# A change to a kernel

A Trainium2 kernel in Tile. Each change is traced through the code before it is run; then its result is given, and at the end why.

## The inputs

From the reference program:

~~~python
D_MODEL = 1024
BATCH = 1
SEQ = 1024
DEPTH = 1
HEAD_DIM = 64
ROT_DIM = HEAD_DIM // 4
ROPE_THETA = 500000.0
NSA_HEADS = 8
NSA_KV_GROUPS = 2
NSA_HPG = NSA_HEADS // NSA_KV_GROUPS
CMP_BLOCK = 32
CMP_STRIDE = 16
CMP_HIDDEN = 256
SLC_BLOCK = 64
SLC_TOPK = 16
WINDOW = 512
NSA_QBLOCK = 64
FORCED_SCORE = 1e4
HGRN_HEADS = 4
HGRN_DK = 64
HGRN_DV = 64
HGRN_CHUNK = 64
MEM_HEADS = 4
MEM_TOKENS = 256
NSA_WIDTH = NSA_HEADS * HEAD_DIM
NSA_KV_WIDTH = NSA_KV_GROUPS * HEAD_DIM
HGRN_WIDTH = HGRN_HEADS * HGRN_DK
MEM_WIDTH = MEM_HEADS * HEAD_DIM
MIX_WIDTH = NSA_WIDTH + HGRN_WIDTH + MEM_WIDTH
IN_SIZES = (NSA_WIDTH, NSA_KV_WIDTH, NSA_KV_WIDTH, NSA_KV_WIDTH, NSA_KV_WIDTH, NSA_KV_WIDTH, NSA_KV_WIDTH,
            3 * NSA_HEADS, HGRN_WIDTH, HGRN_WIDTH, HGRN_WIDTH, HGRN_WIDTH, MEM_WIDTH)
IN_WIDTH = sum(IN_SIZES)
D_FF = 2816
EPS = 1e-6
MASK_VALUE = -1e30
kernel_name = "hybrid_nsa_hgrn2_memory_macaron"
~~~

The reference program's inputs, by name, type and shape:

~~~text
x: float32 [1, 1024, 1024]
mem: float32 [1, 256, 1024]
ffn1_norm: float32 [1, 1024]
ffn1_w_gate: float32 [1, 1024, 2816]
ffn1_w_up: float32 [1, 1024, 2816]
ffn1_w_down: float32 [1, 2816, 1024]
mix_norm: float32 [1, 1024]
w_in: float32 [1, 1024, 2584]
w_out: float32 [1, 1024, 1024]
nsa_q_norm: float32 [1, 64]
nsa_k_norm: float32 [1, 64]
cmp_pos_k: float32 [1, 32, 64]
cmp_w1_k: float32 [1, 2048, 256]
cmp_w2_k: float32 [1, 256, 64]
cmp_pos_v: float32 [1, 32, 64]
cmp_w1_v: float32 [1, 2048, 256]
cmp_w2_v: float32 [1, 256, 64]
nsa_out_norm: float32 [1, 512]
hgrn_lb_logits: float32 [2, 256]
hgrn_out_norm: float32 [1, 256]
mem_norm: float32 [1, 1024]
mem_w_k: float32 [1, 1024, 256]
mem_w_v: float32 [1, 1024, 256]
mem_q_norm: float32 [1, 64]
mem_k_norm: float32 [1, 64]
mem_out_norm: float32 [1, 256]
ffn2_norm: float32 [1, 1024]
ffn2_w_gate: float32 [1, 1024, 2816]
ffn2_w_up: float32 [1, 1024, 2816]
ffn2_w_down: float32 [1, 2816, 1024]
~~~

## The kernel

This version passes the check below. Parts that the changes do not touch are left out, as marked.

~~~python
import numpy as np
from contextlib import ExitStack
from itertools import islice
import concourse.bacc as _bacc
import concourse.bass as bass
import concourse.tile as tile
from concourse import mybir
from concourse.bass_utils import run_bass_kernel_spmd
from concourse.masks import make_identity
F32 = mybir.dt.float32
F32R = mybir.dt.float32r
BF = mybir.dt.bfloat16
# ... lines 13 to 17 left out
S, D, FF, M = 1024, 1024, 2816, 256
NT, KT, NF = S // 128, D // 128, FF // 128
DH = 64
# ... lines 21 to 26 left out
PLACES = {1: range(0, 4), 2: range(4, 8), 5: range(16, 20), 6: range(20, 24), 7: range(24, 28), 3: range(8, 12),
# ... lines 28 to 31 left out
def pipe(jobs):
    live = []
    for job in jobs:
        c = next(job, 0) or 0
        for g in list(live):
            r = next(g, live)
            if r is live:
                live.remove(g)
            else:
                c += r or 0
        live.append(job)
        yield c
    while live:
        c = 0
        for g in list(live):
            r = next(g, live)
            if r is live:
                live.remove(g)
            else:
                c += r or 0
        yield c
def run(gen):
    for _ in gen:
        pass
def merge(a, ta, b, tb):
# ... lines 57 to 59 left out
    while la or lb:
        if la and (not lb or ca / ta <= cb / tb):
            r = next(ga, None)
# ... lines 63 to 67 left out
        else:
            r = next(gb, None)
# ... lines 70 to 74 left out
class Layer:
    def __init__(self, ctx, tc, a):
        self.ctx, self.tc, self.nc, self.a = ctx, tc, tc.nc, a
        nc = self.nc
        self.cp = ctx.enter_context(tc.tile_pool(name="const", bufs=1))
        self.xp = ctx.enter_context(tc.tile_pool(name="xT", bufs=1))
        self.ident = self.cp.tile([128, 128], F32, name="ident")
        make_identity(nc, self.ident)
        self.mhalf = self.cp.tile([128, 8], F32, name="mhalf")
        nc.vector.memset(self.mhalf, -0.5)
        self.ones = self.cp.tile([128, 1], F32, name="ones")
        nc.vector.memset(self.ones, 1.0)
        self.btag = "bank"
        self.xT = [self.xp.tile([128, 2, KT, 512], F32R, name=f"xT{c}") for c in range(2)]
    def pool(self, name, side=None):
        return self.tc.tile_pool(name=name, bufs=1, side=side, reuse_waits="tile")
    def psum(self, name):
        return self.tc.tile_pool(name=name, bufs=1, space=PSUM, reuse_waits="tile")
    def bank(self, name="bank", tag=None, bufs=None):
        return self.ps.tile([128, 512], F32, name=name, tag=tag or self.btag, bufs=bufs or self.nb)
# ... lines 95 to 101 left out
    def pcopy(self, dst, src):
        self.nc.gpsimd.tensor_scalar(dst, src, 1.0, 1.0, op0=ALU.mult, op1=ALU.mult)
    def hilo(self, hi, lo, src, c=None, los=None):
        if c is None:
            self.nc.scalar.activation(hi, src, AF.Copy)
            (los or self.nc.vector).tensor_sub(lo, src, hi)
        else:
            self.nc.scalar.activation(hi, src, AF.Copy, scale=c)
            self.nc.vector.scalar_tensor_tensor(lo, src, c, hi, op0=ALU.mult, op1=ALU.subtract)
    def rcol(self, i):
        return self.rc[i // 4][:, i % 4:i % 4 + 1]
    def mm3(self, out, lhs, rhs, first, last):
        mm = self.nc.tensor.matmul
        mm(out, lhs(0), rhs(0), start=first, stop=False)
        mm(out, lhs(0), rhs(1), start=False, stop=False)
        mm(out, lhs(1), rhs(0), start=False, stop=last)
    def gains(self, p, nm):
# ... lines 119 to 141 stand in the diff
        return r
    def rms_row(self, b, r):
        for j in range(r.shape[1]):
            self.nc.tensor.transpose(b[:, j * 128:(j + 1) * 128], r[:, j:j + 1].to_broadcast([128, 128]), self.ident)
    def rms(self, out, acc, n, keep=None):
        r = self.rms_col(self.cp, self.bank("rc"), acc, n)
        if keep is not None:
            keep.append(r)
        yield 0.8
        b = self.bank("rr")
        self.rms_row(b, r)
        self.nc.scalar.activation(out, b, AF.Copy)
# ... lines 154 to 174 stand in the diff
    def ffn_scale(self, x, gain, k, rr):
        self.nc.vector.scalar_tensor_tensor(x, x, gain[:, k:k + 1], rr, op0=ALU.mult, op1=ALU.mult)
    def ffn_first(self, X, F, gain, rr):
        for k in range(KT):
            self.ffn_scale(X[k][0], gain, k, rr)
# ... lines 180 to 200 stand in the diff
            sub(n12[k], n22[k], n12[k])
            put(7, k, n12[k])
            yield
        for k in range(4):
            put(3, k, n22[k])
            yield
        for k in range(4):
            sub(n21[k], n21[k], n11[k])
            put(4, k, n21[k])
            yield
    def ffn(self, fac, raw, stage, ring, slots, wg, wu, wd, hD, second, xload, tail):
        nc = self.nc
# ... lines 213 to 219 stand in the diff
                self.src, self.m, self.F, self.after, self.last, self.j = src, m, F, after, last, j
                self.A, self.W = {}, {}
        def load(u, i):
            for n in {1: (0,), 2: (1,), 5: (2, 3)}.get(i, ()):
                t = raw.tile([128, 512], F32, name="raw", tag="raw", bufs=13)
                u.A[n] = t[:, :u.m * 128]
                nc.sync.dma_start(u.A[n], u.src[n])
        def prep(u, i):
            A, sub = u.A, nc.gpsimd.tensor_sub
            if i == 5:
                sub(A[0], A[0], A[2])
                nc.gpsimd.tensor_add(A[2], A[2], A[3])
            elif i == 6:
                sub(A[2], A[3], A[0])
            elif i == 3:
                sub(A[1], A[1], A[2])
            s = A[{1: 0, 2: 1, 5: 2, 6: 2, 7: 0, 3: 1, 4: 3}[i]]
            t = fac.tile([128, 2, 512], F32R, name="fac", tag="fac", bufs=4)
            u.W[i] = t[:, :, :u.m * 128]
            self.hilo(u.W[i][:, 0], u.W[i][:, 1], s, los=nc.gpsimd if u.j == len(CHUNKS) - 1 and i in (1, 7) else None)
        def product(u, i):
            if i in (1, 2, 5):
                n = {1: "a", 2: "b", 5: "d"}[i]
                setattr(u, n, self.bank("p" + n, "a" if i == 1 else "d", 4))
            o = getattr(u, {2: "b", 5: "d", 3: "d"}.get(i, "a"))
            for k in range(u.m):
                w = u.W[i][:, :, k * 128:(k + 1) * 128]
                b = u.F[i][k]
                for n, (e, g) in enumerate(((0, 0), (0, 1), (1, 0))):
                    mm(o, w[:, e], b[:, g], start=i in (1, 2, 5) and k == n == 0, stop=k == u.m - 1 and n == 2,
                       skip_group_check=True)
# ... lines 251 to 253 left out
        def gate_up(p):
            st = {}
            def post():
                return st["pre"].pop() if st.get("pre") else ring()
            def keep(n, t):
                nc.sync.dma_start(hD[p][n], t)
            def snap(n, b):
                st[n] = self.six(stage, "s11") if n in ("g11", "u11") else post()
                nc.scalar.activation(st[n], b, AF.Copy)
            def after(w):
                def f(u, i):
                    if p == NP - 1 and i == 5 and w == "g":
                        st["pre"] = [ring() for _ in range(8)]
# ... lines 267 to 274 left out
                    elif i == 2:
                        add(st[w + "11"], u.b)
                    elif i == 7:
                        add(st[w + "22"], u.a)
                    elif i == 3:
                        add(st[w + "12"], u.d)
                    if w == "g" and i == 4:
                        st["g21"] = post()
                        nc.scalar.activation(st["g21"], u.a, AF.Silu)
                    c = {2: "11", 7: "22", 3: "12"}.get(i)
# ... lines 285 to 294 stand in the diff
                        keep(2, st["u22"])
                    elif i == 3:
                        st["T1"], st["T2"] = post(), post()
                        sub(st["T1"], st["u12"], st["u11"])
                        sub(st["u12"], st["u22"], st["u12"])
                        sub(st["T2"], st["u22"], st["T1"])
                        keep(4, st["T1"])
                        keep(5, st["T2"])
                        keep(6, st["u12"])
                    elif i == 4:
                        t = st["g21"]
# ... lines 306 to 308 left out
                        sub(t4, t, st["T2"])
                        keep(3, t4)
                        st.clear()
                return f
            return [Unit(w[p], 4, F, after(n), p == NP - 1 and n == "u") for n, w in (("g", wg), ("u", wu))]
# ... lines 314 to 316 left out
        def down(j, r, FF):
            last = j == len(CHUNKS) - 1
            def after(u, i):
# ... lines 320 to 326 left out
                if last and i in (2, 7, 3, 4):
                    tails.append((2 * r + k, c))
            return Unit(wd[j][r], CHUNKS[j][1], FF, after, r == KT // 2 - 1, j)
        def take(j, i):
            p, m = CHUNKS[j]
            ok = list(free)
# ... lines 333 to 335 left out
                ok = [s for s in free if (s in (7, 14) if i == 4 else s >= 16)]
            if len(ok) < m:
                return None
            at[j, i] = ok[:m]
            for k, s in enumerate(at[j, i]):
                free.remove(s)
                todo.append((s, hD[p + k][{1: 0, 2: 1, 3: 2, 4: 3, 5: 4, 6: 5, 7: 6}[i]]))
            return [slots[s] for s in at[j, i]]
# ... lines 344 to 359 stand in the diff
            for i, nxt in ((5, 0), (6, 1), (7, 2), (3, 0), (4, 0)):
                steps += [(u, i) for u in us]
                steps += [(u, nxt) for u in nx if nxt]
        def bring():
            while pend:
                j, i = pend[0]
                got = take(j, i)
                if got is None:
                    return
                FFs[j][i] = got
                pend.pop(0)
        LA, LD = 3, 4
        N = len(steps)
        for n in range(2):
            load(*steps[n])
        yield
        for n in range(2, LA + LD):
            load(*steps[n])
# ... lines 378 to 383 stand in the diff
            product(u, i)
            u.after(u, i)
            if u.last:
                free.extend(PLACES[i] if u.j is None else at[u.j, i])
                bring()
            for k, c in list(tails):
                if c * KT + k in free:
                    tails.remove((k, c))
                    run(tail(k, c, x[k, c]))
# ... lines 393 to 410 stand in the diff
            for j in range(min(n, nraw)):
                dma(j)
            yield 0
            for j in range(n):
                cs = slice(j * w, (j + 1) * w)
                nc.scalar.activation(t[:, 0, cs], raws[j], AF.Copy)
                (los or (nc.vector, nc.gpsimd))[j % 2].tensor_sub(t[:, 1, cs], raws[j], t[:, 0, cs])
                if j + nraw < n:
# ... lines 419 to 429 stand in the diff
                load(n)
                run(loaded[n][1])
            m = n + 1
            while m < len(todo) and todo[m][0] is None:
                m += 1
            for job in make(loaded[n][0]) if src is not None else make():
                yield job
                load(m)
                for _ in range(2):
                    next(loaded[m][1] if m in loaded else iter(()), None)
    def proj_tok(self, xT, i, W, n, *bank):
        b = self.bank("pj", *bank)
        for k in range(KT):
            self.mm3(b[:, :n], lambda s: xT[i // 4][:, s, k, (i % 4) * 128:(i % 4 + 1) * 128],
                     lambda s: W[:, s, k, :n], k == 0, k == KT - 1)
        return b
    def head_norm(self, pool, src, H, gain, out, c=None):
        nc = self.nc
        sq = pool.tile([128, 256], F32, name="sq", tag="sq", bufs=2)
        nc.scalar.activation(sq[:, :H * 64], src, AF.Square, scale=1.0 if c is None else c)
        ss = pool.tile([128, H], F32, name="hss", tag=f"hss{H}", bufs=3)
        nc.vector.reduce_sum(ss, sq[:, :H * 64].rearrange("p (h d) -> p h d", h=H), axis=AX.X)
# ... lines 452 to 454 left out
        for h in range(H):
            nc.vector.scalar_tensor_tensor(out[:, h], src[:, h * 64:(h + 1) * 64], r[:, h:h + 1], gain,
# ... lines 457 to 468 left out
    def dup(self, pool, src, H, bufs=2, act=False):
        d = pool.tile([128, H, 2, DH], F32, name="dup", tag=f"dup{H}", bufs=bufs)
        s = src[:, :, None, :].to_broadcast([128, H, 2, DH])
# ... lines 472 to 476 left out
    def twice(self, pool, H, bufs=2):
        return pool.tile([128, H, 2, DH], F32, name="dup", tag=f"dup{H}", bufs=bufs)
    def second(self, d):
# ... lines 480 to 487 left out
    def mem_kv(self, p, mkv, wp):
# ... lines 489 to 491 left out
        gain = p.tile([128, KT], F32, name="gainm")
        nc.sync.dma_start(gain, a["mem_norm"])
        kg = p.tile([128, DH], F32, name="mkg")
        nc.sync.dma_start(kg, a["mem_k_norm"].to_broadcast([128, DH]))
        mT = p.tile([128, 2, KT, M], F32R, name="mT")
        acc = p.tile([128, M], F32, name="macc")
        rc = []
        mm = []
        def chunk(n):
            mm.append(p.tile([128, 2, M], F32, name="mm", tag="mm", bufs=3))
            nc.scalar.dma_start(mm[n], a["mem"].rearrange("p (k m) -> p k m", k=KT)[:, 2 * n:2 * n + 2])
        def norm():
            for n in range(3):
                chunk(n)
            Ws.extend(self.w_load(a["mem_w_v"], 256, p, wp, bufs=1, los=(nc.vector, nc.vector)))
            next(Ws[1])
            yield 0
            for k in range(KT):
                x = mm[k // 2][:, k % 2]
                self.hilo(mT[:, 0, k], mT[:, 1, k], x, gain[:, k:k + 1])
                sq = p.tile([128, 256], F32, name="sq", tag="sq", bufs=2) if k else acc
                nc.scalar.activation(sq, x, AF.Square)
                if k:
                    nc.vector.tensor_add(acc, acc, sq)
                if k == 1:
                    chunk(3)
            for _ in Ws[1]:
                yield 0
        Ws = []
        def values(_):
            run(Ws[1])
            return (job(Ws[0], 1, j) for j in range(2))
        def job(W, w, j):
            b = self.bank("mkv")
            for k in range(KT):
                self.mm3(b[:, :256], lambda s: mT[:, s, k, j * 128:(j + 1) * 128],
                         lambda s: W[:, s, k], k == 0, k == KT - 1)
            if not rc:
                rc.append(self.rms_col(p, self.bank("mrc"), acc, D))
            yield 2.6
            if w == 0:
                d = self.twice(p, 4, 1)
                self.head_norm(p, b[:, :256], 4, kg, d[:, :, 0], rc[0][:, j:j + 1])
                d = self.second(d)
                yield 0
                yield 0
                t = self.bank("kT")
# ... lines 539 to 542 left out
            else:
                bv = b[:, :256].rearrange("p (h d) -> p h d", h=4)
                self.hilo(self.VM[j][:, :, 0], self.VM[j][:, :, 1], bv, rc[0][:, j:j + 1])
        return [norm()], lambda W: (job(W, 0, j) for j in range(2)), values
    def compress_proj(self, m1, xT):
        nc, a = self.nc, self.a
        self.cP = P = m1.tile([128, 4, 520], F32, name="cP")
        nc.vector.memset(P[:, :, 512:520], 0.0)
# ... lines 551 to 556 stand in the diff
            d = self.twice(m1, 4)
            nc.scalar.activation(d, c[:, :, None, :].to_broadcast([128, 4, 2, DH]), AF.Copy)
            d = d.rearrange("p h e d -> p (h e d)")
            yield 0
            yield 0
            yield 0
            t = self.bank("cT")
            self.stack_T(t, d, 4)
# ... lines 565 to 568 left out
    def compress(self, m1):
        nc, a = self.nc, self.a
        P = self.cP
# ... lines 572 to 577 left out
        def eighth(n, t, q):
# ... lines 579 to 595 left out
            if q == 0:
                po[0] = self.bank("cw", "hp", 2)
# ... lines 598 to 601 left out
        def finish(n, t):
# ... lines 603 to 608 left out
            pt = self.bank("chT", "hp", 2)
            for k in range(2):
                nc.tensor.transpose(pt[:, k * 128:(k + 1) * 128], hd[:, k * 128:(k + 1) * 128], self.ident)
            hT = m1.tile([128, 2, 128], F32, name="chT", tag="chTs", bufs=1)
            nc.vector.tensor_copy(hT, pt[:, :256].rearrange("p (k n) -> p k n", k=2))
            yield 0.2
            o = self.bank("cko", "hp", 2)
            if t == "k":
                for k in range(2):
                    nc.tensor.matmul(o[:, :DH], hT[:, k], w2[:, n, k], start=k == 0, stop=k == 1)
# ... lines 619 to 621 left out
                d = self.second(d)
                yield 0
                b = self.bank("ckT", "hp", 2)
# ... lines 625 to 627 left out
            else:
                for g in range(2):
                    for k in range(2):
                        nc.tensor.matmul(o[0:64, g * 64:(g + 1) * 64], hT[:, k, g * 64:(g + 1) * 64], w2[:, n, k],
# ... lines 632 to 634 left out
                self.hilo(self.VC[:, :, 0], self.VC[:, :, 1], ov)
# ... lines 636 to 641 left out
        return pipe(jobs())
    def hgrn_proj(self, m1, tp, xT):
# ... lines 644 to 671 left out
        def proj_T(W, c, p):
            b = self.bank("pjT")
            for k in range(KT):
                self.mm3(b, lambda s: W[:, s, k, p * 128:(p + 1) * 128], lambda s: xT[c][:, s, k],
                         k == 0, k == KT - 1)
# ... lines 677 to 686 left out
        def qjob(W, c, p):
# ... lines 688 to 692 left out
            if c == 1 and p == 1:
                yield 0
                bd = None
                for h in range(4):
                    nc.scalar.activation(B[:, h], K[:, h], AF.Ln)
                    nc.vector.tensor_scalar(K[:, h], K[:, h], -1.0, 1.0, op0=ALU.mult, op1=ALU.add)
                    qk = [tp.tile([128, 256], F32, name="qk", tag="sq", bufs=2) for _ in range(2)]
# ... lines 700 to 708 left out
                    bd = bd or self.bank("hd", "hp", 2)
# ... lines 710 to 719 left out
        cp = [(c, p) for c in range(2) for p in range(2)]
        return (lambda W: (fjob(W, c, p) for c, p in cp), lambda W: (qjob(W, c, p) for c, p in cp),
                lambda W: (vjob(W, i) for i in range(NT)))
    def hgrn(self, m1):
# ... lines 724 to 727 left out
        A = m1.tile([128, 2, 4, 128], F32, name="hA")
# ... lines 729 to 734 left out
        def level(qt, l):
# ... lines 736 to 757 left out
            ps = self.bank("lv", "lv", 2)
# ... lines 759 to 766 left out
        def state(qt):
# ... lines 768 to 778 left out
            pt = self.bank("hkT", "hp", 2)
# ... lines 780 to 787 left out
            for ch in range(2):
                i = qt * 2 + ch
                po.append(self.bank("ho", "hp", 2))
                pS = self.bank("hS", "lv", 2)
                for p in range(2):
                    for h in range(2):
                        n = p * 2 + h
                        nc.tensor.matmul(po[ch][:, n * 64:(n + 1) * 64], A[:, ch, n], V[i][:, n * 64:(n + 1) * 64],
                                         start=n == 0, stop=not i, skip_group_check=True)
# ... lines 797 to 815 left out
            sq = m1.tile([128, 8, DH], F32, name="hsq", tag="hx", bufs=4)
# ... lines 817 to 870 left out
    def mem_attention(self, tp, p, xT, ym):
        nc = self.nc
        mm = nc.tensor.matmul
        def job(W, i):
# ... lines 875 to 892 left out
            P = p.tile([128, 4, M], F32, name="PM", tag="PM", bufs=1)
# ... lines 894 to 927 left out
    def q_stack(self, ap, src, u):
        q = ap.tile([128, 2, 256], F32R, name="qs", tag="qs", bufs=4)
        def st():
# ... lines 931 to 943 left out
    def nsa_unit(self, ap, i, pr):
# ... lines 945 to 961 left out
        P, st, slot = {}, {}, []
        q, qst = self.q_stack(ap, self.Q[i][:, 2 * pr:2 * pr + 2], 4 * i + pr)
        def score(hh, brs, last):
            if hh not in P:
# ... lines 966 to 969 left out
                st[hh] = (ap.tile([128, 3], F32, name="mx", tag="mx", bufs=4),
# ... lines 971 to 1007 left out
            for n, (_, w, _, _) in enumerate((cmp, sel, win)):
# ... lines 1009 to 1012 left out
        blocks.append((cols[0], 64, self.VC[:, g]))
        bp = [blocks[n:n + 2] for n in range(0, len(blocks), 2)]
        o = []
        def weigh(n):
            b = self.bank("pT", "tp", 3)
# ... lines 1018 to 1023 left out
            ws = {w for _, w, _ in bp[n]}
            if len(ws) == 1:
                w, f = ws.pop(), 256 * len(bp[n])
                self.hilo(pt[:w, 0, :f], pt[:w, 1, :f], b[:w, :f])
            else:
                for e, (c, w, v) in enumerate(bp[n]):
                    f = slice(e * 256, (e + 1) * 256)
                    self.hilo(pt[:w, 0, f], pt[:w, 1, f], b[:w, f])
            yield 0
            yield 0
            if not o:
                o.append(self.bank("po", "po", 1))
# ... lines 1036 to 1052 left out
    def finish_y(self, ap, i, y, n, c0, mixed, hg=False):
# ... lines 1054 to 1056 left out
        mx = mixed[i // 4]
        o0 = 4 if n else 0
        b = self.bank("yss", "tp", 3)
        sq = ap.tile([128, 2, 128], F32, name="ysq", tag="ysq", bufs=1)
        nc.scalar.activation(sq, y[:, :2], AF.Square)
        quick = C == 4 and i == NT - 1
        add = (nc.vector if quick else nc.gpsimd).tensor_add
        if C == 4:
            s2 = ap.tile([128, 256], F32, name="ysq2", tag="ylo", bufs=1).rearrange("p (c t) -> p c t", c=2)
            nc.scalar.activation(s2, y[:, 2:], AF.Square)
            add(sq, sq, s2)
        add(sq[:, 0], sq[:, 0], sq[:, 1])
        if not quick:
            nc.gpsimd.tensor_mul(y, y, self.og[:, o0:o0 + C, None].to_broadcast([128, C, 128]))
        for _ in range(4):
# ... lines 1072 to 1076 left out
        r = self.rms_col(ap, b, sq[:, 0], C * 128)
        yield 0.2 + (0.4 if hg else 0)
        if hg:
            self.hilo(mx[:, 0, 4:6, t], mx[:, 1, 4:6, t], b[:, 128:384].rearrange("p (c t) -> p c t", c=2))
        for _ in range(7):
            yield 0
        b = self.bank("yrr", "tp", 3)
# ... lines 1084 to 1091 left out
        self.hilo(mx[:, 0, c0:c0 + C, t], mx[:, 1, c0:c0 + C, t], y)
    def attention(self, ap, pp, mixed, fill, last):
# ... lines 1094 to 1097 left out
        slots = [1 if i <= 2 and (i, pr) != (2, 3) else 2 for i, pr in units]
        seq = [u for u in range(len(units)) for _ in range(count[u])]
# ... lines 1100 to 1107 left out
        def order():
            nq = ns = t = p = 0
            qt, pt = {}, {}
            for u in range(-1, len(units)):
                sc = []
                while ns < len(units) and sum(slots[max(u, 0):ns + 1]) <= 4:
# ... lines 1114 to 1116 left out
                todo, k = [], 0
                for n, w in enumerate(we):
                    m = min(len(sc), -(-len(sc) * (n + 1) * 10 // (len(we) * 7)))
                    todo += sc[k:m] + [(None, w)]
                    k = max(k, m)
                todo += sc[k:]
# ... lines 1123 to 1128 left out
                for c, (v, g) in enumerate(todo):
# ... lines 1130 to 1144 left out
                    while nf < -(-len(more) * (c + 1) // len(todo)):
# ... lines 1146 to 1149 left out
                if u >= 0 and units[u][1] == 3:
                    i = units[u][0]
                    yield self.late(self.finish_y(ap, i, self.y[i], 0, 0, mixed))
# ... lines 1153 to 1155 left out
        return pipe(order())
    def idle(self):
        yield 0
    def late(self, g):
        for _ in range(5):
            yield 0
        yield from g
    def w_out_mm(self, b, mixed, j, W, ks=range(KT), first=0, last=KT - 1):
        t = slice((j % 2) * 256, (j % 2 + 1) * 256)
        for k in ks:
            self.mm3(b, lambda s: W(s, k), lambda s: mixed[j // 2][:, s, k, t], k == first, k == last)
    def w_out_ring(self, rp, pieces, w_out, mixed, xsp):
        nc = self.nc
        W = {}
        def load(q):
            raws = []
            def dma(k):
                raws.append(rp.tile([128, 256], F32, name="wor", tag="wor", bufs=3))
                nc.sync.dma_start(raws[k], w_out[q][:, k * 256:(k + 1) * 256])
# ... lines 1175 to 1179 left out
            for k in range(KT):
                nc.scalar.activation(W[q, k][:, 0], raws[k], AF.Copy)
                nc.gpsimd.tensor_sub(W[q, k][:, 1], raws[k], W[q, k][:, 0])
                if k + 3 < KT:
                    dma(k + 3)
                yield 0
        def job(q, e, j):
            xr = xsp[q * 256 + e * 128:q * 256 + (e + 1) * 128, j * 256:(j + 1) * 256]
# ... lines 1188 to 1190 left out
            self.w_out_mm(b, mixed, j, lambda s, k: W[q, k][:, s, e * 128:(e + 1) * 128])
# ... lines 1192 to 1194 left out
        def both(q, j, after):
            xr = xsp[q * 256:(q + 1) * 256, j * 256:(j + 1) * 256].rearrange("(e p) t -> p e t", e=2)
# ... lines 1197 to 1199 left out
            for ks in (range(4, KT), range(4)):
                for e in range(2):
                    self.w_out_mm(b[:, e * 512:e * 512 + 256], mixed, j,
                                  lambda s, k: W[q, k][:, s, e * 128:(e + 1) * 128], ks, 4, 3)
                yield 2.6
                if ks[0]:
                    for _ in range(after):
# ... lines 1207 to 1210 left out
    def w_out(self, mixed, x, q, done):
        def job(W, j, e):
            b = self.bank("wo")[:, :256]
            self.w_out_mm(b, mixed, j, lambda s, k: W[:, s, k, e * 128:(e + 1) * 128])
            yield 2.6
            xc = x[2 * q + e][1][:, (j - 2) * 256:(j - 1) * 256]
            self.nc.vector.tensor_add(xc, xc, b)
            if j == 3:
                done(2 * q + e)
        return lambda W: (job(W, j, e) for j in (2, 3) for e in range(2))
def build(tc, a, out):
    with ExitStack() as ctx:
        L = Layer(ctx, tc, a)
        nc = L.nc
        xsp = tc.dram_tile([D, S], F32, name="xsp")
        hD = [tc.dram_tile([7, 128, 512], F32, name=f"hD{p}") for p in range(NF // 2)]
        def ffn_weights(n):
            return a[f"{n}_w_gate"], a[f"{n}_w_up"], [a[f"{n}_w_down{j}"] for j in range(len(CHUNKS))]
        def x_ring(p):
            return lambda: p.tile([128, 512], F32, name="xr", tag="xr", bufs=16)
        def x_tiles(ring):
            x = [[None, None] for _ in range(KT)]
            for k0, c in ((0, 0), (0, 1), (4, 1), (4, 0)):
                for k in range(k0, k0 + 4):
                    x[k][c] = ring()
            return x
        L.nraw = 4
        L.nb, L.btag = 4, "d"
        ns, fs = ExitStack(), ExitStack()
        nm = ns.enter_context(L.pool("nm", "right"))
        L.ps = fs.enter_context(L.psum("ps1"))
        fac, raw, px = (fs.enter_context(L.pool(n)) for n in ("f1f", "f1r", "f1x"))
        L.rb, L.rc, hT, acc, gm = [], [], L.xT, [], []
        seen = {0: 0, 1: 0}
        def mix_norm(k, c, x):
            nc.scalar.dma_start(xsp[k * 128:(k + 1) * 128, c * 512:(c + 1) * 512], x)
# ... lines 1247 to 1257 stand in the diff
        ring = x_ring(px)
        x = x_tiles(ring)
        def x_in(k, c, t=None):
            t = t or ring()
            nc.sync.dma_start(t, a["x"][k, c])
            return t
        slots = L.ffn_slots(fs.enter_context(L.pool("f1t", "right")).tile([128, 2, 12, 512], F32R, name="T"))
        F = {i: [slots[s] for s in p] for i, p in PLACES.items()}
        second = []
        ffn = L.ffn(fac, raw, nm, ring, slots, *ffn_weights("ffn1"), hD, (s for g in second for s in g), x_in, mix_norm)
        for k in range(KT):
            x_in(k, 0, x[k][0])
# ... lines 1270 to 1282 stand in the diff
        def grp(n, make):
            return (a["w_" + n], GROUPS[n][1], make)
        ws = ExitStack()
        wp, tp = (ws.enter_context(L.pool(n)) for n in ("wp", "tp"))
        L.rt = tp.tile([128, NT, 32], F32, name="rt")
        nc.scalar.dma_start(L.rt, a["rope"].rearrange("p (i c) -> p i c", i=NT))
        for t, n in (("qg", "nsa_q_norm"), ("kg", "nsa_k_norm"), ("mqg", "mem_q_norm")):
            setattr(L, t, tp.tile([128, DH], F32, name=t))
# ... lines 1291 to 1293 left out
        m1x, mcx, mhx, mpx, psx = (ExitStack() for _ in range(5))
        m1 = m1x.enter_context(L.pool("m1"))
        mcp = mcx.enter_context(L.pool("mc"))
        L.ps = psx.enter_context(L.psum("ps2"))
        L.nb = 4
        late = {}
        def open_kv():
            m2 = mc.enter_context(L.pool("m2", "right"))
# ... lines 1302 to 1306 left out
        def kvs(W):
            return L.kv_proj(tp, hT, L.KS, L.VS, False)(W)
        def kvw(W):
            return L.kv_proj(tp, hT, L.KW, L.VW, True)(W)
        def mem(n):
            def make(W=None):
                if n == 0:
                    late["mkv"] = mc.enter_context(L.pool("mkv", "right"))
                    late["mem"] = L.mem_kv(mpx.enter_context(L.pool("memp")), late["mkv"], wp)
# ... lines 1316 to 1318 left out
        def gate(n):
            def make(W=None):
                if n == 0:
                    late["gh"] = L.hgrn_gate(tp, hT)(W)
                return islice(late["gh"], 4)
            return make
        def qm(W):
            mpx.close()
            psx.close()
            L.ps = psx.enter_context(L.psum("ps3"))
            L.nb = 2
            for t in ("sc", "pT"):
                L.bank(t, t, 2)
            m3 = mc.enter_context(L.pool("m3", "right"))
            late["m3"] = m3
            late["ym"] = [m3.tile([128, 2, 128], F32, name=f"ym{i}") for i in range(NT)]
            L.Q = [m3.tile([128, 8, DH], F32, name=f"Q{i}", tag="qa" if i < 4 else "qb", bufs=4) for i in range(NT)]
            return L.mem_attention(tp, mpx.enter_context(L.pool("mema")), hT, late["ym"])(W)
        def q(n):
            return lambda W: L.q_proj(tp, hT, lambda i: L.Q[i][:, 4 * n:4 * n + 4], L.qg, True,
                                        [("bank", 2), ("sc", 2)] if n else [("bank", 2)])(W)
        kvc = L.compress_proj(mcp, hT)
        hf, hq, hv = L.hgrn_proj(m1, tp, hT)
        main = pipe(L.groups(wp, [
# ... lines 1343 to 1355 stand in the diff
        L.og = cst.tile([128, 6], F32, name="og")
        mk = cst.tile([128, 256 + NT * 64], BF, name="mk")
        L.caus, L.edge = mk[:, 0:128], mk[:, 128:256]
        L.cmask = mk[:, 256:].rearrange("p (i n) -> p i n", i=NT)
        L.identb = cst.tile([128, 128], BF, name="identb")
        L.KC = cst.tile([128, 128], F32R, name="KC")
        L.VC = cst.tile([64, 2, 2, DH], F32R, name="VC")
        nc.sync.dma_start(L.og, a["out_gain"])
        nc.gpsimd.dma_start(mk, a["masks"])
        nc.vector.tensor_copy(L.identb, L.ident)
        run(merge(islice(main, 8), 21, L.compress(mcp), 14))
        mcx.close()
        open_kv()
        mh = mhx.enter_context(L.pool("mh"))
        run(merge(islice(main, 20), 52, L.hgrn(mh), 130))
        mhx.close()
        m1x.close()
        run(main)
# ... lines 1374 to 1377 left out
        mixed = L.xT
        aps = ExitStack()
        ap, rp, pp = (aps.enter_context(L.pool(n)) for n in ("ap", "rp", "pp"))
        L.ps = aps.enter_context(L.psum("ps5"))
        L.nsc = 2
        def pieces(q):
            if len(wo) > 4:
                t = [L.probs(F32R) for _ in range(3)]
                return [t[k // 3][:, (k % 3) * 512:(k % 3 + 1) * 512].rearrange("p (s c) -> p s c", s=2)
                        for k in range(KT)]
            return [late[p].tile([128, 2, 256], F32R, name="wo", tag=t, bufs=4)
                    for p, t in (("m3", "qa"), ("mkv", "w")) for _ in range(4)]
        wo = []
        load, job, both = L.w_out_ring(rp, pieces, a["w_out"], mixed, xsp)
        def wload(q):
            wo.append(q)
            return load(q)
        def rest(i):
            return lambda: L.finish_y(ap, i, late["ym"][i], 1, 6, mixed, True)
# ... lines 1397 to 1399 left out
        first = [rest(i) for i in range(4)]
        second = [e for q in range(4) for e in quarter(q, (0, 1)) + [rest(4 + q)]]
# ... lines 1402 to 1405 left out
        run(L.attention(ap, pp, mixed, ((first, 4, 16), (second, 17, 31), (third, 31, 32)), last))
        aps.close()
        mc.close()
        fs = ExitStack()
        pn = fs.enter_context(L.pool("f2n", "right"))
        fac, raw, px = (fs.enter_context(L.pool(n)) for n in ("f2f", "f2r", "f2x"))
        ring = x_ring(px)
        x = x_tiles(ring)
        def x_in2(k, c, t=None):
            t = t or ring()
            nc.sync.dma_start(t, xsp[k * 128:(k + 1) * 128, c * 512:(c + 1) * 512])
            return t
# ... lines 1418 to 1429 stand in the diff
            gain = L.gains(pn, "ffn2_norm")
            for k in range(2):
                x_in2(k, 1, x[k][1])
            for k in range(KT):
                x_in2(k, 0, x[k][0])
            next(st1)
# ... lines 1436 to 1457 stand in the diff
    f = {k: np.ascontiguousarray(v) for k, v in ins.items()}
    d = {"x": np.ascontiguousarray(f["x"].reshape(2, 512, KT, 128).transpose(2, 0, 3, 1)),
         "mem": np.ascontiguousarray(f["mem"].reshape(M, KT, 128).transpose(2, 1, 0)).reshape(128, KT * M)}
    for n in ("ffn1", "mix", "mem", "ffn2"):
        d[n + "_norm"] = np.ascontiguousarray(f[n + "_norm"].reshape(KT, 128).T)
    for n in ("ffn1", "ffn2"):
        for w in ("gate", "up"):
            m = f[f"{n}_w_{w}"].reshape(2, 4, 128, NF // 2, 2, 128)
            d[f"{n}_w_{w}"] = np.ascontiguousarray(m.transpose(3, 4, 0, 2, 1, 5)).reshape(NF // 2, 4, 128, 512)
        m = f[n + "_w_down"].reshape(NF // 2, 2, 128, KT // 2, 2, 128)
        for j, (p, w) in enumerate(CHUNKS):
            t = m[p:p + w].transpose(3, 4, 1, 2, 0, 5)
            d[f"{n}_w_down{j}"] = np.ascontiguousarray(t).reshape(KT // 2, 4, 128, w * 128)
    def cols(w):
        return np.ascontiguousarray(w.reshape(-1, 128, w.shape[-1]).transpose(1, 0, 2)).reshape(128, -1)
    w_in = f["w_in"].reshape(D, -1)
    for n, (c0, c) in GROUPS.items():
        d["w_" + n] = cols(w_in[:, c0:c0 + c])
    for n in "kv":
        d["mem_w_" + n] = cols(f["mem_w_" + n].reshape(D, 256))
        d["cmp_pos_" + n] = np.ascontiguousarray(f["cmp_pos_" + n].reshape(16, 128).T)
        w1 = f["cmp_w1_" + n].reshape(2, 1024, 256)
        d["cmp_w1_" + n] = np.stack([cols(w1[0]), cols(w1[1])])
# ... lines 1481 to 1483 left out
    d["out_gain"] = np.ascontiguousarray(np.concatenate([f["nsa_out_norm"].reshape(4, 128),
                                                         f["mem_out_norm"].reshape(2, 128)]).T)
    d["lb"] = np.ascontiguousarray(f["hgrn_lb_logits"].reshape(4, 128).T)
    w_out = f["w_out"].reshape(D, D)
    d["w_out"] = np.stack([cols(w_out[:, q * 256:(q + 1) * 256]) for q in range(4)])
# ... lines 1489 to 1499 left out
    for L in LEVELS:
        tt = t[(t // L) % 2 == 1]
        lv.append((t[:, None] // (2 * L) == tt[None, :] // (2 * L)) & ((t // L) % 2 == 0)[:, None])
    d["lvl"] = np.concatenate(lv, 1).astype(np.int32)
    return d
def kernel(**ins):
    d = lay(ins)
    nc = _bacc.Bacc("TRN2", target_bir_lowering=False, num_devices=1)
    a = {k: nc.dram_tensor(k, v.shape, mybir.dt.from_np(v.dtype), kind="ExternalInput").ap() for k, v in d.items()}
    out = nc.dram_tensor("out_0_dram", (KT, 2, 128, 512), F32, kind="ExternalOutput").ap()
# ... lines 1510 to 1512 left out
    o = np.asarray(r.results[0]["out_0_dram"]).reshape(KT, 2, 128, 512)
    return np.ascontiguousarray(o.transpose(1, 3, 0, 2)).reshape(1, S, D)
~~~

## The check

Each version is built for the chip and then run in the instruction-level simulator with its race detector on. The run must end, and the outputs must be finite and agree with the reference within bounds. A version can fail by a data race, a semaphore race, a deadlock, NaN or inf, wrong values, a read of memory that it has not written, or a refusal by the build. The simulator fills memory that was never written with NaN and refuses most reads of bytes that still belong to an earlier tile. Tile gives a tile its slot at its first write; tiles of one tag take their slots in the order in which the code first writes them, while other ready work may be reordered; a deadlock over slots is found when the kernel is built.

## Change 1, to the kernel above

~~~diff
--- before.py
+++ after.py
@@ -119,23 +119,21 @@
         g = p.tile([128, 56], F32, name="gain", tag="gain", bufs=1)[:, :KT]
         self.nc.scalar.dma_start(g, self.a[nm])
         return g
-    def sq_add(self, pool, x, acc, k):
+    def sq_add(self, pool, x, acc, k, eng=None):
         nc = self.nc
         if k == 0:
             nc.scalar.activation(acc, x, AF.Square)
         else:
             sq = self.six(pool, "sqx")
             nc.scalar.activation(sq, x, AF.Square)
-            nc.gpsimd.tensor_add(acc, acc, sq)
+            (eng or nc.gpsimd).tensor_add(acc, acc, sq)
     def six(self, pool, name):
         return pool.tile([128, 512], F32, name=name, tag="six", bufs=6)
     def rms_col(self, pool, b, acc, n):
+        nc = self.nc
         m = acc.shape[1] // 128
         for j in range(m):
-            self.nc.tensor.matmul(b[:, j:j + 1], acc[:, j * 128:(j + 1) * 128], self.ones, start=True, stop=True)
-        return self.rsqrt_col(pool, b, m, n)
-    def rsqrt_col(self, pool, b, m, n):
-        nc = self.nc
+            nc.tensor.matmul(b[:, j:j + 1], acc[:, j * 128:(j + 1) * 128], self.ones, start=True, stop=True)
         r = pool.tile([128, m], F32, name="rc", tag=f"rc{m}", bufs=2)
         nc.vector.tensor_scalar(r, b[:, :m], 1.0 / n, EPS, op0=ALU.mult, op1=ALU.add)
         nc.gpsimd.tensor_tensor(r, r, self.mhalf[:, :m], op=ALU.pow)
@@ -154,21 +152,13 @@
         yield 0.8
     def scaled(self, xT, k, x, gain):
         self.hilo(xT[:, 0, k], xT[:, 1, k], x, gain[:, k:k + 1])
+    def stage_tile(self, pool):
+        return pool.tile([128, 512], F32, name="h", tag="h", bufs=4)
     def ffn_slots(self, T):
         x = [self.xT[c][:, :, k] for c in range(2) for k in range(KT)]
         return x + [T[:, :, j] for j in range(T.shape[2])] if T is not None else x
-    def ffn_sums(self, pool, X, c):
-        nc = self.nc
-        b = self.bank("rc")
-        for k in range(KT):
-            t = self.six(pool, "sq")
-            nc.scalar.activation(t, X[k][c], AF.Square)
-            for j in range(4):
-                nc.tensor.matmul(b[:, j:j + 1], t[:, j * 128:(j + 1) * 128], self.ones, start=k == j == 0, stop=k == KT - 1,
-                                 skip_group_check=True)
-            yield b
-    def ffn_rms(self, rc):
-        r = self.rsqrt_col(self.cp, rc, 4, D)
+    def ffn_rms(self, acc):
+        r = self.rms_col(self.cp, self.bank("rc"), acc, D)
         b = self.bank("rr")
         self.rms_row(b, r)
         return b
@@ -180,21 +170,17 @@
             f = F[1 + k // 4][k % 4]
             self.hilo(f[:, 0], f[:, 1], X[k][0], los=self.nc.gpsimd if k < 4 else None)
     def ffn_second(self, pool, X, F, gain, rr):
-        nc = self.nc
-        sub = nc.gpsimd.tensor_sub
+        sub = self.nc.vector.tensor_sub
         n11, n21, n12, n22 = ([X[4 * h + k][t] for k in range(4)] for t in range(2) for h in range(2))
         def put(i, k, t):
             self.hilo(F[i][k][:, 0], F[i][k][:, 1], t)
-        t1 = []
         for k in range(4):
             self.ffn_scale(n12[k], gain, k, rr)
-            t1.append(self.six(pool, "t1"))
-            sub(t1[k], n12[k], n11[k])
-            put(5, k, t1[k])
-            yield
-        for k in range(4):
+            t = self.stage_tile(pool)
+            sub(t, n12[k], n11[k])
+            put(5, k, t)
             self.ffn_scale(n22[k], gain, 4 + k, rr)
-            sub(n11[k], n22[k], t1[k])
+            sub(n11[k], n22[k], t)
             put(6, k, n11[k])
             yield
         for k in range(4):
@@ -213,7 +199,7 @@
         mm = nc.tensor.matmul
         pend, at, tails, todo, x = [], {}, [], [], {}
         free = []
-        F = {i: [slots[s] for s in p] for i, p in PLACES.items()}
+        F = {}
         NP = NF // 2
         class Unit:
             def __init__(self, src, m, F, after, last, j=None):
@@ -285,10 +271,10 @@
                     if c and w == "g":
                         nc.scalar.activation(st["g" + c], st["g" + c], AF.Silu)
                     elif c:
-                        nc.gpsimd.tensor_mul(st["u" + c], st["u" + c], st.pop("g" + c))
+                        nc.vector.tensor_mul(st["u" + c], st["u" + c], st.pop("g" + c))
                     if w == "g":
                         return
-                    sub = nc.gpsimd.tensor_sub
+                    sub = nc.vector.tensor_sub
                     if i == 2:
                         keep(0, st["u11"])
                     elif i == 7:
@@ -344,16 +330,16 @@
         def fetch():
             if todo:
                 s, src = todo.pop(0)
-                t = raw.tile([128, 512], F32, name="h", tag="h", bufs=4)
+                t = self.stage_tile(stage)
                 nc.sync.dma_start(t, src)
-                self.hilo(slots[s][:, 0], slots[s][:, 1], t, los=(nc.vector, nc.gpsimd)[len(todo) % 2])
+                self.hilo(slots[s][:, 0], slots[s][:, 1], t)
         periods = [gate_up(p) for p in range(NP)]
         FFs = []
         for j in range(len(CHUNKS)):
             FFs.append({})
             periods += [[down(j, r, FFs[j]) for r in rr] for rr in ((0, 1), (2, 3))]
             pend += [(j, i) for i in (1, 2, 5, 6, 7, 3, 4)]
-        steps = [(u, i) for us in periods[:2] for i in (1, 2) for u in us]
+        steps = [(u, i) for i in (1, 2) for us in periods[:2] for u in us]
         early = len(steps)
         for n, us in enumerate(periods):
             nx = periods[n + 1] if 0 < n < len(periods) - 1 else ()
@@ -378,6 +364,7 @@
         for n in range(LA):
             prep(*steps[n])
         yield
+        F.update({i: [slots[s] for s in p] for i, p in PLACES.items()})
         for n, (u, i) in enumerate(steps):
             if n + LA + LD < N:
                 load(*steps[n + LA + LD])
@@ -393,18 +380,20 @@
             if n + LA < N:
                 prep(*steps[n + LA])
             fetch()
-            for _ in range(2 if n < early else 1):
-                next(second, None)
+            next(second, None)
         assert not tails
-    def w_load(self, src, c, pool, rpool=None, n=8, kt=KT, bufs=2, los=None, rtags=None):
+    def w_load(self, src, c, pool, rpool=None, n=8, kt=KT, bufs=2, los=None, rtags=None, got=None):
         nc = self.nc
+        n = len(got) if got else n
         nraw = len(rtags) if rtags else self.nraw
         rtags = rtags or [("wraw", nraw)]
         t = pool.tile([128, 2, kt * c], F32R, name="whl", tag="whl", bufs=bufs)
         def steps():
             w = kt * c // n
-            raws = []
+            raws = got or []
             def dma(j):
+                if got:
+                    return
                 tag, m = rtags[j % len(rtags)]
                 raws.append((rpool or pool).tile([128, w], F32, name="wraw", tag=tag, bufs=m))
                 nc.sync.dma_start(raws[j], src[:, j * w:(j + 1) * w])
@@ -419,11 +408,11 @@
                     dma(j + nraw)
                 yield 0
         return t.rearrange("p s (k c) -> p s k c", k=kt), steps()
-    def groups(self, wp, todo, on_dve):
+    def groups(self, wp, todo, on_dve, got):
         loaded = {}
         def load(n):
             if n < len(todo) and n not in loaded:
-                loaded[n] = self.w_load(todo[n][0], todo[n][1], wp,
+                loaded[n] = self.w_load(todo[n][0], todo[n][1], wp, got=None if n else got,
                                         los=(self.nc.vector,) * 2 if n in on_dve else None)
         for n, (src, c, make) in enumerate(todo):
             if src is not None:
@@ -551,6 +540,7 @@
         def job(W, i):
             b = self.proj_tok(xT, i, W, 256)
             yield 2.6
+            yield 0
             c = m1.tile([128, 4, DH], F32, name="cc", tag="cc", bufs=2)
             nc.scalar.activation(c, b[:, :256].rearrange("p (h d) -> p h d", h=4), AF.Copy, scale=self.rcol(i))
             self.rope(m1, c[:, 0:2], i, 2)
@@ -1247,11 +1237,24 @@
             if not acc:
                 gm.append(L.gains(nm, "mix_norm"))
                 acc.extend(L.six(nm, "acc") for c in range(2))
-            L.scaled(hT[c], k, x, gm[0])
-            L.sq_add(nm, x, acc[c], seen[c])
-            seen[c] += 1
-            yield 0
+            if k >= 4 and not first:
+                for j in range(4):
+                    first.append(L.stage_tile(nm))
+                    nc.sync.dma_start(first[j], a["w_kvc"][:, j * 512:(j + 1) * 512])
+            def rest():
+                L.scaled(hT[c], k, x, gm[0])
+                L.sq_add(nm, x, acc[c], seen[c], nc.vector if c else None)
+                seen[c] += 1
+            if c:
+                later.append(rest)
+            else:
+                rest()
+            yield 0
+        later, first = [], []
         def mix_rms(c):
+            if c:
+                for f in later:
+                    f()
             L.rb.append(L.six(nm, "rb"))
             return L.rms(L.rb[c], acc[c], D, L.rc)
         gain = L.gains(nm, "ffn1_norm")
@@ -1270,13 +1273,17 @@
         next(ffn)
         for k in range(KT):
             x_in(k, 1, x[k][1])
-        rr = L.ffn_rms(list(L.ffn_sums(nm, x, 0))[0])
+        sums = [L.six(nm, "sum") for c in range(2)]
+        for k in range(KT):
+            L.sq_add(nm, x[k][0], sums[0], k, nc.vector)
+        rr = L.ffn_rms(sums[0])
         next(ffn)
         L.ffn_first(x, F, gain, rr)
-        rr = L.ffn_rms(list(L.ffn_sums(nm, x, 1))[0])
+        for k in range(KT):
+            L.sq_add(nm, x[k][1], sums[1], k)
+        rr = L.ffn_rms(sums[1])
         second.append(L.ffn_second(nm, x, F, gain, rr))
         run(ffn)
-        run(mix_rms(0))
         fs.close()
         L.btag = "bank"
         mc = ExitStack()
@@ -1343,13 +1350,15 @@
             grp("kvc", kvc), grp("fh", hf), grp("qh", hq), grp("ih", hv), grp("kvs", kvs), grp("kvw", kvw),
             grp("gh", gate(0)), (None, 0, mem(0)), (None, 0, gate(1)), (a["mem_w_k"], 256, mem(1)), (None, 0, mem(2)),
             (None, 0, lambda: [L.idle() for _ in range(4)]), grp("qm", qm), grp("q0", q(0)), grp("q1", q(1))],
-            (9, 13, 14)))
+            (0, 9, 13, 14), first))
+        run(islice(main, 2))
+        run(mix_rms(0))
         g = mix_rms(1)
-        for n in (3, 1):
-            run(islice(main, n))
-            next(g)
+        run(islice(main, 4))
+        next(g)
+        run(islice(main, 1))
         run(g)
-        run(islice(main, 10))
+        run(islice(main, 7))
         ns.close()
         cst = mc.enter_context(L.pool("mixc", "right"))
         L.hg = [cst.tile([128, 256], F32, name=f"hg{i}") for i in range(NT)]
@@ -1418,12 +1427,15 @@
         def store(k, c, t):
             nc.sync.dma_start(out[k, c], t)
             yield 0
-        slots = L.ffn_slots(None)
-        second = []
-        F = {i: [slots[s] for s in PLACES[i]] for i in (1, 2)}
+        slots, second = L.ffn_slots(None), []
+        ffn = L.ffn(fac, raw, pn, ring, slots, *ffn_weights("ffn2"), hD, (s for g in second for s in g), x_in2, store)
         L.btag = "d"
         with L.pool("wr2", "right") as wr, L.pool("wp2", "right") as wp, L.psum("ps6") as L.ps:
             L.nb, L.nraw = 4, 6
+            sums = [L.six(pn, "sum") for c in range(2)]
+            def spill(k):
+                nc.sync.dma_start(xsp[k * 128:(k + 1) * 128, 512:], x[k][1])
+                L.sq_add(pn, x[k][1], sums[1], k + 4, nc.vector)
             W0, st0 = L.w_load(a["w_out"][0], 256, wp, wr, 4)
             W1, st1 = L.w_load(a["w_out"][1], 256, wp, wr, 4)
             next(st0)
@@ -1436,22 +1448,23 @@
             for k in range(2, KT):
                 x_in2(k, 1, x[k][1])
             run(st0)
-            run(pipe(L.w_out(mixed, x, 0, lambda k: None)(W0)))
+            for k in range(4, KT):
+                L.sq_add(pn, x[k][1], sums[1], k - 4)
+            run(pipe(L.w_out(mixed, x, 0, spill)(W0)))
             run(st1)
-            rr = L.ffn_rms(list(L.ffn_sums(pn, x, 0))[0])
-            run(pipe(L.w_out(mixed, x, 1, lambda k: None)(W1)))
-            L.ffn_first(x, F, gain, rr)
             for k in range(KT):
-                nc.sync.dma_start(xsp[k * 128:(k + 1) * 128, 512:], x[k][1])
-            rc = list(L.ffn_sums(pn, x, 1))[0]
-            rr = L.ffn_rms(rc)
+                L.sq_add(pn, x[k][0], sums[0], k, nc.vector)
+            rr = L.ffn_rms(sums[0])
+            next(ffn)
+            next(ffn)
+            w1 = pipe(L.w_out(mixed, x, 1, spill)(W1))
+            next(w1)
+            L.ffn_first(x, {i: [slots[s] for s in PLACES[i]] for i in (1, 2)}, gain, rr)
+            run(w1)
+            rr = L.ffn_rms(sums[1])
         L.ps = fs.enter_context(L.psum("ps7"))
-        slots = L.ffn_slots(fs.enter_context(L.pool("f2t", "right")).tile([128, 2, 12, 512], F32R, name="T"))
-        F = {i: [slots[s] for s in p] for i, p in PLACES.items()}
-        ffn = L.ffn(fac, raw, pn, ring, slots, *ffn_weights("ffn2"), hD,
-                    L.ffn_second(pn, x, F, gain, rr), x_in2, store)
-        next(ffn)
-        next(ffn)
+        slots[:] = L.ffn_slots(fs.enter_context(L.pool("f2t", "right")).tile([128, 2, 12, 512], F32R, name="T"))
+        second.append(L.ffn_second(pn, x, {i: [slots[s] for s in p] for i, p in PLACES.items()}, gain, rr))
         run(ffn)
         fs.close()
 def lay(ins):
~~~

### Trace

1. Hunks in order.
 - `sq_add` gains `eng`. `rsqrt_col` is folded into `rms_col`. `stage_tile` (tag "h", 4 × 2 KiB) is added and used from the stage pool (nm/pn) instead of raw.
 - `ffn_sums` (PSUM sums) gives way to SBUF sums in tag "six".
 - `ffn_second` loses the `t1` list, uses VectorE and yields 16 times.
 - In `ffn`, F is filled after the second yield, some multiplies move to VectorE, and `fetch` uses `stage_tile(stage)`.
 - The first eight steps become all i=1, then all i=2, with one `next(second)` per step.
 - `w_load`/`groups` take `got`. `compress_proj` gains one `yield 0`.
 - `mix_norm` prefetches w_kvc into `first` and defers c=1 to `later`. `mix_rms(0)` moves past `fs.close()`.
 - The main split becomes 2, 4, 1, 7. ffn2 starts before `w_out` q=1 and uses `spill`, `slots[:] =` and `second.append`.

2. `sq_add` and the sums. Does any sum accumulate before it is written? ffn1 runs k=0..7, and k=0 takes `activation(acc, x, AF.Square)`. In ffn2, `sq_add(pn, x[k][1], sums[1], k - 4)` for k=4..7 gives indices 0..3. Then `spill` gives k+4 = 4,5 (q=0) and 6,7 (q=1). Eight terms, the first of them an overwrite, so the sums are complete. `rms_col` does four matmuls into columns 0..3, each with start and stop, before anything reads them. The adds are SBUF only, legal on VectorE and GpSimd.

3. `ffn_second` timing. Nexts 0..3 fill F[5] and F[6], 4..7 fill F[7], 8..11 F[3], 12..15 F[4]. Steps 0..7 are the early ones. Then i=5 is at 8 and 9, i=6 at 10 and 11, i=7 at 12 and 13, i=3 at 14 and 15, i=4 at 16 and 17. F[3] is complete after step 11 and F[4] after step 15, before 14 and 16. F[5] is complete after step 3, before 8. Every operand is written before its product.
 In the loop, `t` is read by `put(5…)` and by `sub(n11[k], n22[k], t)` before it is dropped. `n11` is overwritten only after `ffn_first` used it. The order is sound.

4. Step reorder against slots. Tag "a" has four banks and receives four i=1 groups (two periods × two units). Tag "d" receives four i=2 groups. The rr bank in "d" is freed by nexts 0..3, which depend on no product.
 "six" holds at most four s11 tiles at this point, beside dying sums, of six.
 Raw has 13: after eight steps of loads 8 tiles live; the i=5 loads of steps 8 and 9 (iterations 1 and 2) make 12. Step 18's two loads come at iteration 11. By then `prep` of i=6 (iterations 7, 8) has freed two A[2] tiles and of i=7 (9, 10) two A[0] tiles: 8 + 2 = 10. At iteration 12 it is at most 12. Slots come from a free pool, so a cycle would need the count to exceed 13, and it does not.

5. Tag "h" when `first` takes all four slots. Could a later `fetch` wait for a slot held until the projections? `first` is filled only for k >= 4, where `tails.append((2 * r + k, c))` needs r >= 2. The periods run `((0, 1), (2, 3))`, so r=0 and 1 of the last chunk have already multiplied with i=1..7, each with its slots filled by `fetch`. `todo` is therefore empty of anything still to be fetched, and the four slots only wait for older readers. No cycle.

6. `got`. Piece width is `kt * c // n` = 8·256/4 = 512; the tiles are [128, 512] and the DMA reads columns j·512..(j+1)·512 of w_kvc. `dma` returns at once and `raws` is the four tiles. `got=None if n else got` restricts it to group 0. The list is passed by reference; the later rebinding `first = [rest(i) ...]` leaves it alone. Those tiles live in nm, closed after 14 steps of main, and are read in step 1.

7. `later`. With c=1, x is a ring tile, apparently from px (the lines setting `x[k, c]` are left out), and `rest` runs after `fs.close()`. Does another tile overwrite x first? Releases depend on all accessors, so a new tile on those bytes waits for `rest`. The old code shows a read past a close too: rr from ps6 is read by `ffn_second` after the `with` ends.
 Does `rest` depend on anything placed on px's bytes? It needs gm, `hT[1]`, sqx and acc, all in nm or xT. The earlier `mix_rms(0)` needs two "bank" slots; pj0 and pj1 hold two of four. "six" then serves acc0, rb0, acc1, the sqx tiles and rb1 in turn. No cycle is visible.

8. Is rc or hT[1] read early? Pipe step n starts job n−1. Step 2 advances job 0 only to the new `yield 0`, so `rcol(0)` comes in step 3, after `run(mix_rms(0))` appended rc[0]. Job 4 starts at step 5 and reads hT[1]; `mix_rms(1)` ran `later` before steps 3..6. Job 4's `rcol(4)` comes in step 7, after `next(g)` appended rc[1]. Steps total 2+4+1+7 = 14, as before (3+1+10). Each read has its writer ahead.

9. ffn2. The two early `next(ffn)` only load raws and prep three fac tiles (of four); no PSUM. F is filled on the third next, after `slots[:] =` put 28 entries in the same list object. `ffn_first` writes slots 0..7, xT[0], while w1 runs j in (2, 3), which reads `mixed[1]`, so the data do not overlap. rc, rr and the first "wo" bank fit in four.
 `spill` writes only k=0..3 back; rows k>=4 were loaded from xsp and not altered by q=0,1, so xsp still holds them. The scale in `ffn_second` comes after the spill DMA in traced order, which Tile orders.

10. Space. The h tag leaves raw (−8 KiB) and enters nm/pn (+8 KiB). In the ffn2 tail: 65536 + 16384 + 26624 + 32768 + 20704 + 49152 = 211168 bytes plus roughly 0.7 KiB of constants, under about 208 KiB, unchanged in sum.

11. Weighing. No fault follows from the printed lines. The riskiest new access is `rest` reading x after `fs.close()`; it is closed by `later` running inside `mix_rms(1)` before step 3 of main, with releases waiting for all accessors. Remaining doubt lies in the unseen nm-phase space total and in slot order. The version is expected to pass.

Verdict before the run: it passes the check (chance of passing: 73 in 100).

### Result

The version passed the check. It also gave the right result on a Trainium2 chip.

## Why change 1 passed

A near version deadlocked:

~~~text
DeadlockException: Deadlock detected!
Tile h_5098 (needed by I-5099, InstDMACopy from kernel.py::334) is waiting for a slot of tag 'h' (without tag= or offset=, a tile's tag is its name) of pool 'nm' (bufs=4); all of that tag's slots are held by h_5005, h_5007, h_5009, h_5011.
If the tiles on a line above must be live at the same time, raise bufs= for their tag or give some of them another tag.
  line 1522, in kernel: with tile.TileContext(nc, schedule_with_timeline_sim=True) as tc:
~~~

From that version to this one:

~~~diff
--- before.py
+++ after.py
@@ -1238,4 +1238,5 @@
                 gm.append(L.gains(nm, "mix_norm"))
                 acc.extend(L.six(nm, "acc") for c in range(2))
+            if k >= 4 and not first:
                 for j in range(4):
                     first.append(L.stage_tile(nm))
~~~

The easy place to break is tag "h" of pool nm. `fetch` takes its tiles with `self.stage_tile(stage)`, stage being nm, and `mix_norm` takes four more for w_kvc. The tag has `bufs=4`. The four in `first` are read only by `w_load` through `got`, in `groups`, which is traced after `run(ffn)`. Once they hold the tag, any later `fetch` waits for them.

In the near version the four loads sat under `if not acc:`, so the first tail took all four slots. Its message shows this: h_5098, needed by I-5099 (InstDMACopy at line 334, by the hunk header `nc.sync.dma_start(t, src)` in `fetch`), waits while h_5005, h_5007, h_5009 and h_5011 hold the tag. Their numbers lie two apart, which fits the tile-and-DMA pairs of the `first` loop and not `fetch`, which issues more instructions per tile. Why those four could not drain is not in the message; likely the projections need space that ffn1 still occupies.

`if k >= 4 and not first:` delays them to a tail with k >= 4, hence r >= 2. The passing build shows that no unservable `fetch` remains after that point. The exact moment rests on left-out lines of `take`, `after` and the chunk list.

Deciding rule, from the check's text, the code and the message: tiles of one tag take slots in write order, and four held until after ffn1 block any later one.

The trace in hindsight. Step 5 decided it: it asked exactly the question of the near version's deadlock. Its closing is partly false. "have already multiplied with i=1..7" does not hold: with `nx`, the i=2 steps of r=2 and 3 follow i=7 of r=0 and 1 but precede their i=3 and i=4, so only 1, 2, 5, 6 and 7 are sure. Hence "`todo` is therefore empty" was not shown; the tail's wait on `c * KT + k in free` and left-out lines decide that. The passing build settles it. It also settles the nm-phase space total that step 10 left open and the slot cycles of steps 4 and 7. Step 4 has a false step: `prep` of i=6 does not free A[2], because i=3 still reads it in `sub(A[1], A[1], A[2])` (iterations 11 and 12, after that iteration's load). So only the two A[0] tiles are free by iteration 11, and the count there is 10 + 2 = 12, not 8 + 2 = 10; the peak of 12, under 13, is unchanged. The other recounts (14 steps of main, 16 yields, a peak of 12 raw tiles, 211168 bytes) stand. Step 11 ranked `rest` above this tag.

To carry over. When a prefetch takes every slot of a tag that an earlier phase still uses, and its reader is traced after that phase, check in the unrolled step order that the phase writes no further tile of that tag after the prefetch.
